# A change to a kernel

A Trainium2 kernel in raw Bass. Each change is traced through the code before it is run; then its result is given, and at the end why.

## The inputs

From the reference program:

~~~python
D_MODEL = 1024
BATCH = 1
SEQ = 256
DEPTH = 2
CTX_LEN = 256
GRID_W = 64
POOL_WIDTH = 512
POOL_WINDOWS = (2, 4, 8, 16)
POOL_GROUPS = len(POOL_WINDOWS)
POOL_GC = POOL_WIDTH // POOL_GROUPS
N_HEADS = 4
HEAD_DIM = 64
V_DIM = 2 * HEAD_DIM
QK_WIDTH = N_HEADS * 2 * HEAD_DIM
ATTN_WIDTH = N_HEADS * V_DIM
MIX_WIDTH = POOL_WIDTH + ATTN_WIDTH
IN_WIDTH = POOL_WIDTH + 2 * QK_WIDTH + ATTN_WIDTH
ROT_AXIS = HEAD_DIM // 2
ROPE_BASE = 10000.0
D_FF = 4 * D_MODEL
Q_BLOCK = 128
N_ADA = 6
EPS = 1e-6
N_EVEN = (DEPTH + 1) // 2
N_ODD = DEPTH // 2
A_HEADS = 8
A_HEAD_DIM = 64
A_WIDTH = A_HEADS * A_HEAD_DIM
MOBA_BLOCK = 256
MOBA_TOPK = 3
Q_CHUNK = 64
ROPE_THETA = 10000.0
B_HEADS = 8
B_HEAD_K = 32
B_HEAD_V = 64
B_KEY_WIDTH = B_HEADS * B_HEAD_K
B_VAL_WIDTH = B_HEADS * B_HEAD_V
GLA_GATE_RANK = 16
GLA_GATE_NORM = 16.0
GLA_CHUNK = 64
MIX_WIDTH_2 = A_WIDTH + B_VAL_WIDTH
EVEN_PROJ = 3 * A_WIDTH + 2 * B_KEY_WIDTH + B_VAL_WIDTH + GLA_GATE_RANK + B_VAL_WIDTH
def setup_inputs(seed=0):
    out = dict(first_inputs(seed))
    for name, value in second_inputs(seed + 1).items():
        if name != "x":
            out[name + "_2"] = value
    return out
def setup_inputs(seed=0):
    import zlib
    import numpy as np
    out = dict(_drawn_inputs(seed))
    spreads = {}
    factors = {'g_mix': 3.302,
     'lam_q2': 2.757,
     'lam_k2': 3.224,
     'g_subln': 4.524,
     'ffn_norm_g_2': 5.909,
     'final_norm_g_2': 22.885,
     'ev_gla_norm_g_2': 3.064,
     'od_b_a_2': 200.0,
     'od_b_x_2': 200.0,
     'od_w_in_2': 26.432,
     'od_conv_w_2': 27.096,
     'od_conv_b_2': 64.0,
     'od_w_a_2': 64.0,
     'od_w_x_2': 64.0,
     'od_lambda_2': 64.0,
     'od_w_out_2': 26.504,
     'ffn_conv_b_2': 3.389}
    for name, (base, spread) in spreads.items():
        noise = np.random.default_rng([zlib.crc32(name.encode()), seed]).standard_normal(out[name].shape)
        drawn = base * np.exp(spread * noise) if base else spread * noise
        out[name] = __import__('jax').numpy.asarray(drawn.astype(out[name].dtype))
    for name, factor in factors.items():
        out[name] = (out[name] * factor).astype(out[name].dtype)
    return out
~~~

## The kernel

This version passes the check below. Parts that the changes do not touch are left out, as marked.

~~~python
import concourse.bass as bass
from concourse import mybir
from contextlib import ExitStack
import math
import numpy as np
F32 = mybir.dt.float32
F32R = mybir.dt.float32r
I32 = mybir.dt.int32
ALU = mybir.AluOpType
ACT = mybir.ActivationFunctionType
AX_X = mybir.AxisListType.X
P = 128
D = 1024
KT = D // P
SEQ = 256
ALLT = 2 * SEQ
# ... lines 17 to 20 left out
N_WOUT = [8, 52]
# ... lines 22 to 60 left out
def build_program(nc, w_stream, w_ada, x_in, vec_in, cst_in, pool_mats, gla_masks, w_pool, w_gk, w_gk2,
                  out):
    ctx = ExitStack()
    with ctx:
        base = (nc.sbuf_base + 31) // 32 * 32
        top = [base]
        def place(name, shape, dt=F32, at=None):
            size = 4
            for d in shape[1:]:
                size *= d
            if at is None:
                at = top[0]
                top[0] += size
            return nc.alloc_sbuf_tensor_at(name, shape, dt, offset=at)
        x = place("x", [P, KT, ALLT])
        h_hi = place("h_hi", [P, KT, ALLT], F32R)
        h_lo = place("h_lo", [P, KT, ALLT], F32R)
        g_base = top[0]
        g_hi = place("g_hi", [P, KT, ALLT], F32R)
        g_lo = place("g_lo", [P, KT, ALLT], F32R)
# ... lines 81 to 85 left out
        acc2 = place("acc2", [P, 2, ALLT])
        a_base = top[0]
        sq = place("sq", [P, 2, 2, ALLT])
# ... lines 89 to 92 left out
        wp = place("wp", [P, 2, 4, P])
# ... lines 94 to 98 left out
        KB = 1024
        ada_r = [place(f"ada_r{i}", [P, KT * CH], at=r_base + 8 * i * KB) for i in range(4)]
        ada_g = [place(f"ada_g{i}", [P, KT * CH], at=g_base + 8 * i * KB) for i in range(4)]
        qT = place("qT", [P, 4, ALLT], at=r_base)
        kT = place("kT", [P, 4, ALLT], at=r_base + 8 * KB)
        v_tok = place("v_tok", [P, 4, 512], at=r_base + 16 * KB)
        u_tok = place("u_tok", [P, 4, 512], at=r_base + 24 * KB)
        h_raw = place("h_raw", [P, 2, ALLT], at=r_base + 18 * KB)
        relu = place("relu", [P, 2, 2, ALLT], at=r_base + 16 * KB)
        relu2 = place("relu2", [P, 2, ALLT], at=r_base + 24 * KB)
# ... lines 109 to 127 left out
        xr = place("xr", [P, KT, SEQ], at=r_base + 8 * KB)
        rg_r = place("rg_r", [P, KT, SEQ], at=r_base + 16 * KB)
        rg_i = place("rg_i", [P, KT, SEQ], at=r_base + 24 * KB)
        prob = place("prob", [P, 2, 2, 512], at=g_base)
        wgt = place("wgt", [P, 2, 512], at=g_base + 8 * KB)
# ... lines 133 to 139 stand in the diff
        y_out = place("y_out", [P, KT, SEQ], at=g_base)
        a_p = place("a_p", [P, 2, 4, SEQ], at=g_base)
        a_pT = place("a_pT", [P, 2, 4, P], at=g_base + 8 * KB)
        a_o = place("a_o", [P, 2, SEQ], at=g_base + 12 * KB)
        attn = place("attn", [P, 4, 2, 2, P], at=g_base)
        attnX = place("attnX", [P, 4, 2, P], at=g_base + 8 * KB)
        dec = place("dec", [P, 2, 2, SEQ], at=g_base + 16 * KB)
        gq = place("gq", [P, 2, 2, SEQ], at=g_base + 24 * KB)
        gk = place("gk", [P, 2, 2, SEQ], at=g_base + 28 * KB)
        b_o = place("b_o", [P, 512], at=g_base + 20 * KB)
        b_sq = place("b_sq", [P, 512], at=g_base + 22 * KB)
        b_raw = place("b_raw", [P, 4, P], at=g_base + 12 * KB)
        gl_e = place("gl_e", [P, 2, SEQ], at=g_base + 12 * KB)
        gl_z = place("gl_z", [P, 2, SEQ], at=g_base + 14 * KB)
        gmask = place("gmask", [P, 8, P], I32, at=a_base)
        xr_hi = place("xr_hi", [P, KT, SEQ], F32R, at=g_base)
        xr_lo = place("xr_lo", [P, KT, SEQ], F32R, at=g_base + 8 * KB)
        rg_a = place("rg_a", [P, KT, SEQ], at=g_base + 16 * KB)
        rg_t = place("rg_t", [P, KT, SEQ], at=g_base + 24 * KB)
        ps = ctx.enter_context(nc.psum_tensor("ps", [P, 8, 512], F32))
# ... lines 160 to 170 left out
        pool_in, glam_in, gk_in = sem("pool_in"), sem("glam_in"), sem("gk_in")
# ... lines 172 to 177 left out
        py_done, py_copied, po_done, po_hi, po_lo = (
            sem("py_done"), sem("py_copied"), sem("po_done"), sem("po_hi"), sem("po_lo"))
        scores, nmax, exps, wgt_ready, wgtT_done, wgtT_copied, pv_done = (
            sem("scores"), sem("nmax"), sem("exps"), sem("wgt_ready"), sem("wgtT_done"), sem("wgtT_copied"),
# ... lines 182 to 208 left out
        def V(name, i=0, n=1):
            return vec[:, VEC[name] + i:VEC[name] + i + n]
        def C(name, n=256):
            return cst[:, CST[name]:CST[name] + n]
        ones, ident, causal = C("ones", P), C("ident", P), C("causal", P)
# ... lines 214 to 217 left out
        S_EPS, S_STD, S_RS, S_MAX, S_Z, S_R, S_NLAM, S_GS = 0, 1, 5, 9, 25, 33, 41, 43
        S_SQRT, S_LE, S_LAMP, S_OSS, S_OSTD, S_ORS = 45, 49, 53, 64, 80, 96
        def sm(c, n=1):
            return small[:, c:c + n]
        S2 = place("small2", [P, 64])
        assert top[0] <= nc.sbuf_usable_end, top[0]
        NORMS = [("mod", 0, 0, ALLT), ("mod", 0, 1, ALLT), ("mod", 1, 0, ALLT), ("mod", 1, 1, SEQ),
# ... lines 225 to 228 left out
        G0 = {"mlp0": 0, "mlp1": 32, "ffn0": 64, "od": 88, "ffn1": 96}
        X_AT = [0, 12, 44, 56, 88, 88, 104, 140, 154, 190]
        MOBA = {("S", 0): 0, ("S", 1): 3, ("S", 2): 6, ("S", 3): 9}
        for _u in range(4):
            MOBA["T", _u], MOBA["V", _u], MOBA["O", _u] = (MOBA["S", _u] + _d for _d in (2, 3, 4))
# ... lines 234 to 239 stand in the diff
        def _(sp):
            sp.dma_start(vec[:, :], vec_in).then_inc(vec_in_s, 16)
            for i in range(ADA_START):
                if i == 4:
                    sp.dma_start(x[:, :, :], x_in).then_inc(x_in_s, 16)
# ... lines 245 to 262 left out
        def _(pool):
            pool.memset(sm(S_EPS), EPS).then_inc(eps_set, 1)
            pool.memset(c_win[:, :, :], 0.0).then_inc(c_zero, 1)
            pool.dma_start(cst[:, :], cst_in).then_inc(cst_in_s, 16)
            for i in range(ADA_WIN):
                pool.wait_ge(ada_done, ADA_START + i - 1 if i >= 2 else 5 + i)
                pool.dma_start(ada_g[i % 2][:, :], w_ada[ADA_START + i]).then_inc(ada_win_in[i % 2], 16)
                if i == 1:
                    pool.wait_ge(ada_done, ADA_START)
                    pool.dma_start(wp[:, :, :, :], w_pool).then_inc(pool_in, 16)
                    pool.dma_start(pmat[:, :, :, :], pool_mats).then_inc(pool_in, 16)
# ... lines 274 to 279 left out
            pool.dma_start(pmat[:, :, :, :], pool_mats).then_inc(pool_in, 16)
# ... lines 281 to 286 left out
        def _(pe):
            mm = nc.tensor.matmul
# ... lines 289 to 294 left out
            def gemm_f(n, hi, lo, cols, ready, at=same, bank=None, free=None, middle=None):
                start_chunk(n, at, free)
                s = n % 2
                bank = 2 * s if bank is None else bank
                for k in range(KT):
                    if k == KT // 2:
                        pe.wait_ge(lo_ready, at(n + 1))
                        if middle is not None:
                            middle()
                    if ready is not None:
                        pe.wait_ge(ready[0], at_of(ready, at)(k + 1))
                    for m in range(2):
                        o = ps[:, bank + m, 0:cols.stop - cols.start]
                        wh, wl = w_hi[:, s, k, m * P:(m + 1) * P], w_lo[:, s, k, m * P:(m + 1) * P]
                        mm(o, wh, hi[:, k, cols], start=(k == 0), stop=False)
                        mm(o, wh, lo[:, k, cols], start=False, stop=False)
                        last = mm(o, wl, hi[:, k, cols], start=False, stop=(k == KT - 1))
                    if k == KT // 2 - 1:
                        last.then_inc(half_used, 1)
                last.then_inc(gemm_done, 1)
            def gemm_f_pair(n, hi, lo, cols, ready, at=same, free=(None, None), early=KT - 2,
                            middle=None):
                def part(n, ks):
                    s = n % 2
                    for k in ks:
                        if k == KT // 2:
                            pe.wait_ge(lo_ready, at(n + 1))
                        if ready is not None:
                            pe.wait_ge(ready[0], at_of(ready, at)(k + 1))
                        for m in range(2):
                            o = ps[:, 2 * s + m, 0:cols.stop - cols.start]
                            wh, wl = w_hi[:, s, k, m * P:(m + 1) * P], w_lo[:, s, k, m * P:(m + 1) * P]
                            mm(o, wh, hi[:, k, cols], start=(k == 0), stop=False)
                            mm(o, wh, lo[:, k, cols], start=False, stop=False)
                            last = mm(o, wl, hi[:, k, cols], start=False, stop=(k == KT - 1))
                        if k == KT // 2 - 1:
                            last.then_inc(half_used, 1)
                    return last
                for c in range(2):
                    start_chunk(n + c, at, free[c])
                    part(n + c, range(early))
                if middle is not None:
                    middle()
                for c in range(2):
                    part(n + c, range(early, KT)).then_inc(gemm_done, 1)
            def gemm_1(n, middle):
# ... lines 341 to 343 left out
                for m in range(2):
                    for k in range(KT):
                        o = ps[:, s, m * SEQ:(m + 1) * SEQ]
                        wh, wl = w_hi[:, s, k, m * P:(m + 1) * P], w_lo[:, s, k, m * P:(m + 1) * P]
                        mm(o, wh, h_hi[:, k, 0:SEQ], start=(k == 0), stop=False)
                        mm(o, wh, h_lo[:, k, 0:SEQ], start=False, stop=False)
                        last = mm(o, wl, h_hi[:, k, 0:SEQ], start=False, stop=(k == KT - 1))
                        if m and k == KT // 2 - 1:
                            last.then_inc(half_used, 1)
                    if m == 0:
                        middle()
# ... lines 355 to 359 left out
            def gemm_t(n, tiles, ready=None, bank=None, free=None, middle=None):
# ... lines 361 to 364 left out
                bank = 2 * s if bank is None else bank
                for i in range(tiles):
                    o = ps[:, bank + i // 2, (i % 2) * CH:(i % 2 + 1) * CH]
                    t = slice(i * P, (i + 1) * P)
                    for k in range(KT):
                        if i == 0 and k == KT // 2:
                            pe.wait_ge(lo_ready, n + 1)
                        mm(o, h_hi[:, k, t], w_hi[:, s, k, :], start=(k == 0), stop=False)
                        mm(o, h_lo[:, k, t], w_hi[:, s, k, :], start=False, stop=False)
                        last = mm(o, h_hi[:, k, t], w_lo[:, s, k, :], start=False, stop=(k == KT - 1))
                        if i == tiles - 1 and k == KT // 2 - 1:
                            last.then_inc(half_used, 1)
                    if i == 0 and middle is not None:
                        middle()
                last.then_inc(gemm_done, 1)
            def ada_chunk(i, group, weights, landed, count):
# ... lines 381 to 383 left out
                for k in range(KT):
                    j = k % 4
                    last = mm(ps[32 * j:32 * j + 32, 7, 0:CH], c_win[:, k, C_ZERO - 2 * i:C_ZERO - 2 * i + 32],
# ... lines 387 to 389 left out
            def ada_columns(group, n, it=None):
                pe.wait_ge(rows_ready, group + 1 if it is None else it + (group + 1))
                pe.wait_ge(ada_ready, group if it is None else it + group)
                for half in range(2):
                    last = mm(ps[:, 6, half * 2 * n:(half + 1) * 2 * n], rows[:, half * P:(half + 1) * P],
                              cst[:, CST["sel"]:CST["sel"] + 2 * n], start=True, stop=True)
                last.then_inc(col_done, 1)
            def norm_sums(k):
# ... lines 398 to 400 left out
                for j in range(nt):
                    for i, part in enumerate((acc2[:, 0], sq[:, 1, 0], sq[:, 1, 1])):
                        last = mm(ps[:, 4, j:j + 1], part[:, j * P:(j + 1) * P], ones[:, 0:1], start=(i == 0), stop=(i == 2))
                last.then_inc(ss_done, 1)
            def norm_broadcast(k):
                nt = NORMS[k][3] // P
                pe.wait_ge(diag_ready, k + 1)
                mm(ps[:, 5, 0:nt * P], ones, diag[:, 0:nt, :], start=True, stop=True).then_inc(rbc_ready, 1)
# ... lines 409 to 442 stand in the diff
                    u, kb = u0 + i, (ALLT - units[i][2]) // P
                    pe.wait_ge(wgt_ready, u + 1)
                    if i:
                        pe.wait_ge(wgtT_copied, u)
                    for b in range(kb):
                        last = nc.tensor.transpose(ps[:, 0, b * P:(b + 1) * P], wgt[:, u % 2, b * P:(b + 1) * P], ident)
                    last.then_inc(wgtT_done, 1)
                def values(i):
                    qt, hd, k0 = units[i]
                    u, kb = u0 + i, (ALLT - k0) // P
                    pe.wait_ge(wgtT_copied, u + 1)
                    if hd == 0 and i >= 4:
                        pe.wait_ge(o_copied, q0 + i // 4)
                    for b in range(kb):
                        last = mm(ps[:, 1, hd * P:(hd + 1) * P], wgtT[:, u % 2, b * P:(b + 1) * P],
                                  v_tok[:, k0 // P + b, hd * P:(hd + 1) * P], start=(b == 0), stop=(b == kb - 1))
                    last.then_inc(pv_done, 1)
# ... lines 460 to 475 stand in the diff
                        outputs(q0 + q)
                    pe.wait_ge(olo_ready, q0 + len(units) // 4)
                pe.wait_ge(o_copied, q0 + len(units) // 4)
                return finish
            pe.wait_ge(c_ready, 1)
            for n in range(ADA_START):
# ... lines 482 to 484 left out
                if n == 1:
                    pe.wait_ge(cst_in_s, 16)
                    pe.wait_ge(lam_prod, 1)
                    mm(ps[:, 0, 0:4], ones, small[:, S_LAMP:S_LAMP + 4], start=True, stop=True).then_inc(lam_sum, 1)
# ... lines 489 to 493 left out
            for l in range(2):
                n0 = N_WIN[l]
                hr = (h_ready, H0[f"win{l}"])
                for c in range(8):
                    n = n0 + c
                    if c < 4:
                        width = ALLT if l == 0 or c >= 2 else SEQ
                        gemm_f(n, h_hi, h_lo, slice(0, width), hr if c == 0 else None)
# ... lines 502 to 504 left out
                        if c in (2, 4, 6):
                            ada_columns(1 + c // 2, 4)
                        for m in range(2):
                            ada_chunk(2 * (c % 2) + m, 2 + c // 2, ada_g[m], ada_win_in[m], 16 * (c + 1))
                if l == 0:
# ... lines 510 to 528 stand in the diff
                    def ada_next(i):
                        if l == 0:
                            ada_chunk(i, it + 6, ada_r[i % 2], ada_mlp_in[i % 2], it * 48 + 16 * (i // 2 + 1))
                    for c in range(8):
                        n = N_MLP[l] + c
                        if c < 4:
                            gemm_f(n, h_hi, h_lo, width, (h_ready, H0[f"mlp{l}"]) if c == 0 else None, at)
                            ada_next(c)
                        elif c == 4:
                            gemm_f_pair(n, g_hi, g_lo, width, (g_ready, G0[f"mlp{l}"], 8, it), at)
                            ada_next(4)
                        elif c > 5:
                            gemm_f(n, g_hi, g_lo, width, None, at)
# ... lines 542 to 547 left out
            def moba(step, u):
                qt, hh, B = u // 2, u % 2, 2 + 3 * (u % 2)
                if step == "S":
# ... lines 551 to 555 left out
                    for j in range(4):
                        r = slice(64 * (j % 2), 64 * (j % 2) + 64)
                        last = mm(ps[:, B + j % 2, j // 2 * SEQ:j // 2 * SEQ + (qt + 1) * P],
                                  aq[r, 2 * hh + j // 2, qt * P:(qt + 1) * P], ak[r, 2 * hh + j // 2, 0:(qt + 1) * P],
                                  start=True, stop=True)
                    last.then_inc(m_scores, 1)
                elif step == "T":
                    pe.wait_ge(m_exp, u + 1)
                    for kb in range(qt + 1):
                        for j in range(4):
                            last = nc.tensor.transpose(ps[:, B + kb, j * P:(j + 1) * P], a_p[:, u % 2, j, kb * P:(kb + 1) * P],
                                                       ident)
                    last.then_inc(m_T, 1)
                elif step == "V":
                    pe.wait_ge(m_Tc, u + 1)
                    for j in range(4):
                        hd = 4 * hh + j
                        for kb in range(qt + 1):
                            last = mm(ps[:, B + 2, j * 64:(j + 1) * 64], a_pT[:, kb, j, :], av[:, kb, hd * 64:(hd + 1) * 64],
                                      start=(kb == 0), stop=(kb == qt))
                    last.then_inc(m_pv, 1)
                else:
                    pe.wait_ge(m_o, u + 1)
                    for i in range(2):
                        last = nc.tensor.transpose(ps[:, B + 2, SEQ + i * P:SEQ + (i + 1) * P], a_o[:, u % 2, i * P:(i + 1) * P],
                                                   ident)
# ... lines 582 to 585 left out
            for c in range(12):
                n = N_EV + c
                if c == 0:
                    gemm_f(n, h_hi, h_lo, slice(0, SEQ), (h_ready, H0["ev"]), bank=2)
                    pe.wait_ge(wgk_lo_ready, 1)
                    for k in range(KT):
                        mm(ps[0:16, 6, 0:SEQ], wgk_hi[:, k, :], h_hi[:, k, 0:SEQ], start=(k == 0), stop=False)
                        mm(ps[0:16, 6, 0:SEQ], wgk_hi[:, k, :], h_lo[:, k, 0:SEQ], start=False, stop=False)
                        last = mm(ps[0:16, 6, 0:SEQ], wgk_lo[:, k, :], h_hi[:, k, 0:SEQ], start=False, stop=(k == KT - 1))
# ... lines 595 to 659 left out
            for w in range(2):
# ... lines 661 to 667 left out
                for b in range(4):
                    for m in range(2):
                        o = ps[:, 4 * (1 - w) + b, m * SEQ:(m + 1) * SEQ]
                        for kk in range(2):
                            k = 2 * b + kk
                            wh, wl = w_hi[:, s, k, m * P:(m + 1) * P], w_lo[:, s, k, m * P:(m + 1) * P]
                            mm(o, wh, xr_hi[:, k, :], start=(kk == 0), stop=False)
                            mm(o, wh, xr_lo[:, k, :], start=False, stop=False)
                            last = mm(o, wl, xr_hi[:, k, :], start=False, stop=(kk == 1))
# ... lines 677 to 679 left out
            for n in N_GATE[1:]:
                if n == N_GATE[2]:
                    pe.wait_ge(sig_i, 2)
                gemm_f(n, h_hi, h_lo, slice(0, SEQ), None)
            gemm_f_pair(N_ODOUT, xr_hi, xr_lo, slice(0, SEQ), (rg_ylo, 0), early=KT // 2)
            for c in (2, 3):
                gemm_f(N_ODOUT + c, xr_hi, xr_lo, slice(0, SEQ), None)
# ... lines 687 to 690 left out
        def _(act):
# ... lines 692 to 695 left out
            def split_hi(n, at=same, it=None, per=0, parts=(0, 1)):
# ... lines 697 to 699 left out
                for part in parts:
# ... lines 701 to 704 left out
                    k = slice(part * KT // 2, (part + 1) * KT // 2)
                    A(w_hi[:, n % 2, k, :].rearrange("p k n -> p (k n)"), w_raw[:, n % 4, k.start * CH:k.stop * CH], ACT.Copy)\
# ... lines 707 to 715 left out
            def norm_root(k):
                w = NORMS[k][3]
                A(sm(S_SQRT), sm(S_EPS), ACT.Sqrt)
                act.wait_ge(ss_done, k + 1)
                A(small[:, S_STD:S_STD + w // P], ps[:, 4, 0:w // P], ACT.Sqrt, bias=sm(S_EPS), scale=1.0 / D)\
# ... lines 721 to 726 left out
            def norm_split(k):
                mode, p1, p2, w = NORMS[k]
                if H_NORM[k] is not None:
                    for t in range(KT):
                        n = KT * H_NORM[k] + t
                        act.wait_ge(norm_raw, n + 1)
                        if mode == "gain":
                            last = A(h_hi[:, t, 0:w], h_raw[:, t % 2, 0:w], ACT.Copy)
                        else:
                            for s in range(w // SEQ):
# ... lines 737 to 755 stand in the diff
                    act.wait_ge(nmax, u + 1)
# ... lines 757 to 763 stand in the diff
                    u, w = u0 + i, ALLT - units[i][2]
                    act.wait_ge(wgtT_done, u + 1)
                    A(wgtT[:, u % 2, 0:w], ps[:, 0, 0:w], ACT.Copy).then_inc(wgtT_copied, 1)
                def copy_o(q):
                    act.wait_ge(pv_done, u0 + 4 * (q - q0 + 1))
                    A(o_raw[:, q - q0, :], ps[:, 1, :], ACT.Copy).then_inc(o_copied, 1)
                def o_squares(q):
                    act.wait_ge(o_copied, q + 1)
                    if q > q0:
                        act.wait_ge(oss_ready, q)
                    A(o_sq[:, :], o_raw[:, q - q0, :], ACT.Square).then_inc(osq_ready, 1)
# ... lines 775 to 791 stand in the diff
                o_squares(q0 + nq - 1)
                A(sm(S_SQRT), sm(S_EPS), ACT.Sqrt)
                act.wait_ge(oss_ready, q0 + nq)
                A(small[:, S_OSTD:S_OSTD + 4 * nq], small[:, S_OSS:S_OSS + 4 * nq], ACT.Sqrt, bias=sm(S_EPS), scale=1.0 / P)\
                    .then_inc(ostd_ready, 1)
                for q in range(nq):
                    out_hi(q0 + q)
# ... lines 799 to 801 left out
            A(c_win[:, :, C_ZERO:C_ZERO + 2], V("c", 0, 16).rearrange("p (k s) -> p k s", s=2), ACT.Silu).then_inc(c_ready, 1)
            act.wait_ge(lam_sum, 1)
            A(sm(S_LE, 4), ps[:, 0, 0:4], ACT.Exp).then_inc(lam_exp, 1)
# ... lines 805 to 807 left out
            norm_root(0)
            split_hi(0)
            split_hi(1, parts=(0,))
            norm_split(0)
            split_hi(1, parts=(1,))
# ... lines 813 to 822 stand in the diff
                    if c < 3:
                        split_hi(n + 2, parts=(1,))
                    squares(2 * l + 1, c, n)
                norm(2 * l + 1, lambda: split_hi(N_MLP[l] + 1, parts=(1,)))
                w = ALLT if l == 0 else SEQ
# ... lines 828 to 858 left out
            def moba(step, u):
                qt, hh, B = u // 2, u % 2, 2 + 3 * (u % 2)
                if step == "S":
                    act.wait_ge(m_max, u + 1)
                    for j in range(4):
                        last = A(a_p[:, u % 2, j, 0:(qt + 1) * P], ps[:, B + j % 2, j // 2 * SEQ:j // 2 * SEQ + (qt + 1) * P],
                                 ACT.Exp, bias=sm(S_MAX + 4 * (u % 2) + 2 * (j % 2) + j // 2), scale=0.125,
                                 accum_out=sm(S_Z + 4 * (u % 2) + j))
                    last.then_inc(m_exp, 1)
                elif step == "T":
# ... lines 869 to 871 left out
                    A(a_pT[:, 0:qt + 1, :, :].rearrange("p k h t -> p k (h t)"), ps[:, B:B + qt + 1, :], ACT.Copy)\
                        .then_inc(m_Tc, 1)
                elif step == "O":
                    act.wait_ge(m_oT, u + 1)
                    t = slice(SEQ + qt * P, SEQ + (qt + 1) * P)
                    A(h_hi[:, 2 * hh:2 * hh + 2, t], ps[:, B + 2, SEQ:2 * SEQ].rearrange("p (i t) -> p i t", i=2), ACT.Copy)\
                        .then_inc(m_hi, 1)
            def decays(lv):
# ... lines 880 to 883 left out
                A(d, d, ACT.Exp, scale=-1.0 / 32).then_inc(l_dec, 1)
            act.wait_ge(gk_in, 32)
            A(wgk_hi[:, :, :], wgk[:, :, :], ACT.Copy).then_inc(wgk_hi_ready, 1)
            for c in range(12):
# ... lines 888 to 892 left out
                if c == 0:
                    act.wait_ge(gk_done, 1)
                    A(gkT[:, :], ps[0:16, 6, 0:SEQ], ACT.Copy).then_inc(gk_copied, 1)
                if c == 2:
# ... lines 897 to 899 left out
                    A(gl_e[:, :, :], gl_e[:, :, :], ACT.Exp, scale=-1.0).then_inc(e_ready, 1)
# ... lines 901 to 917 left out
            for t in range(2):
                act.wait_ge(b_rawr, t + 1)
                A(h_hi[:, 4:8, SEQ + t * P:SEQ + (t + 1) * P], b_raw[:, :, :], ACT.Copy).then_inc(b_hi, 1)
# ... lines 921 to 926 left out
            def ffn(l):
                def body(it, third):
# ... lines 929 to 933 left out
                    for c in range(12):
# ... lines 935 to 941 left out
                        if c < 8:
                            p = c % 2
                            act.wait_ge(gemm_done, at(n + 1))
                            for m in range(2):
                                o = 32 * p + 2 * (c // 2) + m
                                last = A(conv_y[:, p, m, :], ps[:, 2 * (n % 2) + m, 0:SEQ], ACT.Identity,
                                         scale=conv_w[:, o + 16:o + 17], bias=conv_w[:, o + 24:o + 25])
# ... lines 949 to 953 left out
                        if c < 8 and c % 2:
# ... lines 955 to 957 left out
                            A(g_hi[:, c - 1:c + 1, 0:SEQ], ffn_p[:, :, :], ACT.Copy).then_inc(prod_hi, 1)
# ... lines 959 to 963 left out
            A(S2[:, 0:8], V("lam_od", 0, 8), ACT.Abs).then_inc(lam_e, 1)
            act.wait_ge(lam_e, 1)
            A(S2[:, 0:8], S2[:, 0:8], ACT.Exp, scale=-1.0).then_inc(lam_e, 1)
            for c in range(4):
# ... lines 968 to 977 left out
                A(xr_hi[:, 2 * c:2 * c + 2, :], xr[:, 2 * c:2 * c + 2, :], ACT.Copy).then_inc(xc_hi, 1)
# ... lines 979 to 1005 left out
            def y_hi(i):
                act.wait_ge(rg_y, i + 1)
                A(xr_hi[:, RG_TILES[i], :], rg_r[:, RG_TILES[i], :], ACT.Copy).then_inc(rg_yhi, 1)
# ... lines 1009 to 1027 left out
        def _(dve):
            TT, TS, STT, CP = nc.vector.tensor_tensor, nc.vector.tensor_scalar, nc.vector.scalar_tensor_tensor, nc.vector.tensor_copy
# ... lines 1030 to 1052 left out
            def norm_diagonal(k):
# ... lines 1054 to 1057 left out
                TT(diag[:, 0:nt, :], bc(ident, nt), bcl(small[:, S_RS:S_RS + nt], P), ALU.mult).then_inc(diag_ready, 1)
# ... lines 1059 to 1063 left out
            def norm_apply(k):
                mode, p1, p2, w = NORMS[k]
                dve.wait_ge(rbc_ready, k + 1)
                if mode in ("x", "out"):
                    dst, done = (x, x_final) if mode == "x" else (y_out, out_ready)
                    for t in range(KT):
                        STT(dst[:, t, 0:w], x[:, t, 0:w], V(p1, t), ps[:, 5, 0:w], ALU.mult, ALU.mult).then_inc(done, 1)
                    return
                h0 = KT * H_NORM[k]
                def lo(t):
                    dve.wait_ge(norm_hi, h0 + t + 1)
                    if mode == "gain":
                        last = TT(h_lo[:, t, 0:w], h_raw[:, t % 2, 0:w], h_hi[:, t, 0:w].bitcast(F32), ALU.subtract)
                    else:
                        for s in range(w // SEQ):
                            c = slice(s * SEQ, (s + 1) * SEQ)
                            last = STT(h_lo[:, t, c], h_raw[:, t % 2, c], ada[:, p1, 24 * p2 + t, s:s + 1],
                                       h_hi[:, t, c].bitcast(F32), ALU.add, ALU.subtract)
                    last.then_inc(h_ready, 1)
                for t in range(KT):
                    if t >= 2:
                        dve.wait_ge(h_ready, h0 + t - 1)
                    if mode == "gain":
                        STT(h_raw[:, t % 2, 0:w], x[:, t, 0:w], V(p1, t), ps[:, 5, 0:w], ALU.mult, ALU.mult)\
                            .then_inc(norm_raw, 1)
                    else:
                        for s in range(w // SEQ):
                            c = slice(s * SEQ, (s + 1) * SEQ)
                            last = STT(h_raw[:, t % 2, c], x[:, t, c], mod[:, p1, p2, t, s:s + 1], ps[:, 5, c], ALU.mult,
# ... lines 1093 to 1111 left out
            def ada_mod(l, which):
                own.step(TS(mod[:, l, which, :, :], ada[:, l, 8 + 24 * which:16 + 24 * which, :], 1.0, None, ALU.add))
                own.join()
                return TT(mod[:, l, which, :, :], mod[:, l, which, :, :], bcl(V(("g_mix", "g_mlp")[which] + str(l), 0, 8), 2),
                          ALU.mult)
            def rope(dst, c, b, cos, sin, tmp, width, src=None):
# ... lines 1118 to 1120 left out
                for q in range(4):
                    f, t = slice(32 * q, 32 * q + 32), slice(32 * (q ^ 1), 32 * (q ^ 1) + 32)
                    last = TT(tmp[t, :, :], src[f], bc(sin[f, :], 2), ALU.mult)
                if width > SEQ:
                    last = CP(dst[:, 2 * c:2 * c + 2, SEQ:width], ps[:, b:b + 2, SEQ:width])
                return last
            def rope_add(dst, c, tmp, n):
# ... lines 1128 to 1146 stand in the diff
                def weights(i):
                    u, w = u0 + i, ALLT - units[i][2]
                    dve.wait_ge(exps, u + 1)
                    if u:
                        dve.wait_ge(wgt_ready, u)
                    own.step(nc.vector.reciprocal(small[:, S_R:S_R + 2], small[:, S_Z + 2 * (u % 2):S_Z + 2 * (u % 2) + 2]))
                    own.join()
                    own.step(TT(sm(S_R + 1), sm(S_R + 1), sm(S_NLAM + l), ALU.mult))
                    if i >= 2:
                        dve.wait_ge(wgtT_done, u - 1)
                    own.step(TS(wgt[:, u % 2, 0:w], prob[:, u % 2, 0, 0:w], sm(S_R), None, ALU.mult))
                    own.join()
                    STT(wgt[:, u % 2, 0:w], prob[:, u % 2, 1, 0:w], sm(S_R + 1), wgt[:, u % 2, 0:w], ALU.mult, ALU.add)\
                        .then_inc(wgt_ready, 1)
                def o_sums(q):
                    dve.wait_ge(osq_ready, q + 1)
                    c = S_OSS + 4 * (q - q0)
                    nc.vector.tensor_reduce(small[:, c:c + 4], o_sq[:, :].rearrange("p (h d) -> p h d", h=4), AX_X, ALU.add)\
                        .then_inc(oss_ready, 1)
                def normed(q):
                    if q - q0 >= 2:
                        dve.wait_ge(oT_done, q - 1)
                    c = S_ORS + 4 * (q - q0)
                    TT(o_n[:, q % 2, :].rearrange("p (h d) -> p h d", h=4), o_raw[:, q - q0, :].rearrange("p (h d) -> p h d", h=4),
                       bcl(small[:, c:c + 4], P), ALU.mult).then_inc(on_ready, 1)
                def out_lo(q):
# ... lines 1173 to 1190 stand in the diff
                own.join()
                normed(q0)
                for q in range(nq):
                    if q + 1 < nq:
                        normed(q0 + q + 1)
                    out_lo(q0 + q)
            def gated(n, tile0, l, part, at=same):
                dve.wait_ge(gemm_done, at(n + 1))
                for m in range(2):
                    for s in range(2 - l):
                        c = slice(s * SEQ, (s + 1) * SEQ)
                        t = tile0 + m
                        last = STT(x[:, t, c], ps[:, tile0 % 4 + m, c], ada[:, l, part + t, s:s + 1], x[:, t, c],
                                   ALU.mult, ALU.add)
                last.then_inc(psum_free, 1)
            def added(n, tile0, at=same):
                dve.wait_ge(gemm_done, at(n + 1))
                t = slice(tile0, tile0 + 2)
                TT(x[:, t, 0:SEQ], ps[:, 2 * (n % 2):2 * (n % 2) + 2, 0:SEQ], x[:, t, 0:SEQ], ALU.add).then_inc(psum_free, 1)
            dve.wait_ge(vec_in_s, 16)
            for l in range(2):
                last = TT(small[:, S_LAMP + 2 * l:S_LAMP + 2 * l + 2], V(f"lam{l}", 0, 2), V(f"lam{l}", 2, 2), ALU.mult)
            last.then_inc(lam_prod, 1)
            dve.wait_ge(lam_exp, 1)
            for l in range(2):
                own.step(TT(sm(S_NLAM + l), sm(S_LE + 2 * l + 1), sm(S_LE + 2 * l), ALU.subtract))
                own.step(TS(sm(S_GS + l), V(f"g_sub{l}"), 1.0 - LAM_INIT[l], None, ALU.mult))
                own.join()
                own.step(TS(sm(S_NLAM + l), sm(S_NLAM + l), -LAM_INIT[l], None, ALU.add))
# ... lines 1220 to 1234 left out
            for l in range(2):
                cos, sin = C("cos"), C("sin")
                for c in range(8):
# ... lines 1238 to 1241 left out
                    if c < 4:
                        dst = (qT, kT)[c // 2]
                        rope(dst, c % 2, b, cos, sin, rope_tmp, ALLT if l == 0 or c >= 2 else SEQ).then_inc(psum_free, 1)
                        rope_add(dst, c % 2, rope_tmp, n)
                    else:
                        dst = (v_tok, u_tok)[c // 2 - 2]
# ... lines 1248 to 1250 left out
                    split_lo(n + 2, parts=(1,))
                    if l == 0:
                        if c in (2, 4, 6):
                            ada_columns(0, 1 + c // 2, 4, 8 + 4 * c)
                        if c % 2:
# ... lines 1256 to 1265 stand in the diff
                    split_lo(n + 2, parts=(0,))
                    gated(n, 2 * c, l, 16)
                    if c < 3:
                        split_lo(n + 2, parts=(1,))
                    if c:
# ... lines 1271 to 1276 left out
                w = ALLT if l == 0 else SEQ
                per = 8
                def quarter(it, q):
                    def at(n):
                        return n + per * q if it is None else it * per + n
                    for c in range(8):
# ... lines 1283 to 1285 left out
                        if c < 4:
# ... lines 1287 to 1295 left out
                            TT(g_lo[:, 2 * c:2 * c + 2, 0:w], relu2[:, :, 0:w], g_hi[:, 2 * c:2 * c + 2, 0:w].bitcast(F32),
                               ALU.subtract).then_inc(g_ready, 2)
# ... lines 1298 to 1325 left out
            def moba(step, u):
                qt, hh, B, m4 = u // 2, u % 2, 2 + 3 * (u % 2), 4 * (u % 2)
                t = slice(SEQ + qt * P, SEQ + (qt + 1) * P)
                if step == "S":
                    dve.wait_ge(m_scores, u + 1)
                    s4 = ps[:, B:B + 2, :].rearrange("p b (c x) -> p b c x", c=2)
                    for b in range(2):
                        d = s4[:, b, :, qt * P:(qt + 1) * P]
# ... lines 1334 to 1347 left out
                elif step == "O":
                    dve.wait_ge(m_hi, u + 1)
                    TT(h_lo[:, 2 * hh:2 * hh + 2, t], ps[:, B + 2, SEQ:2 * SEQ].rearrange("p (i t) -> p i t", i=2),
                       h_hi[:, 2 * hh:2 * hh + 2, t].bitcast(F32), ALU.subtract).then_inc(m_lo, 1)
# ... lines 1352 to 1365 left out
            TT(wgk_lo[:, :, :], wgk[:, :, :], wgk_hi[:, :, :].bitcast(F32), ALU.subtract).then_inc(wgk_lo_ready, 1)
# ... lines 1367 to 1442 left out
            for t in range(2):
# ... lines 1444 to 1451 left out
                TT(h_lo[:, 4:8, c], b_raw[:, :, :], h_hi[:, 4:8, c].bitcast(F32), ALU.subtract).then_inc(b_lo, 1)
# ... lines 1453 to 1460 left out
            def ffn(l):
                def body(it, third):
# ... lines 1463 to 1471 left out
                    for c in range(12):
# ... lines 1473 to 1494 left out
                        if c < 8 and c % 2:
# ... lines 1496 to 1498 left out
                            TT(g_lo[:, c - 1:c + 1, 0:SEQ], ffn_p[:, :, :], g_hi[:, c - 1:c + 1, 0:SEQ].bitcast(F32),
                               ALU.subtract).then_inc(g_ready, 2)
# ... lines 1501 to 1525 left out
            for c in range(4):
# ... lines 1527 to 1543 left out
                TT(xr_lo[:, t, :], xr[:, t, :], xr_hi[:, t, :].bitcast(F32), ALU.subtract).then_inc(g_ready, 2)
# ... lines 1545 to 1551 left out
            def decay(half):
# ... lines 1553 to 1556 left out
                STT(rg_t[:, t, :], rg_r[:, t, :], 1.0, rg_t[:, t, :], ALU.add, ALU.mult).then_inc(rg_s, 1)
# ... lines 1558 to 1570 left out
            def y_lo(i):
                dve.wait_ge(rg_yhi, i + 1)
                t = RG_TILES[i]
                TT(xr_lo[:, t, :], rg_r[:, t, :], xr_hi[:, t, :].bitcast(F32), ALU.subtract).then_inc(rg_ylo, t.stop - t.start)
# ... lines 1575 to 1727 left out
~~~

## The check

Each version is built for the chip and then run in the instruction-level simulator with its race detector on. The run must end, and the outputs must be finite and agree with the reference within bounds. A version can fail by a data race, a semaphore race, a deadlock, NaN or inf, wrong values, a read of memory that it has not written, or a refusal by the build. The simulator fills memory that was never written with NaN and refuses most reads of bytes that still belong to an earlier tile.

## Change 1, to the kernel above

~~~diff
--- before.py
+++ after.py
@@ -133,7 +133,7 @@
         wgtT = place("wgtT", [P, 2, 512], at=g_base + 12 * KB)
         o_sq = place("o_sq", [P, 512], at=g_base + 16 * KB)
         o_n = place("o_n", [P, 2, 512], at=g_base + 18 * KB)
-        o_raw = place("o_raw", [P, 4, 512], at=g_base + 24 * KB)
+        o_raw = place("o_raw", [P, 4, 512], at=a_base)
         rope_tmp = place("rope_tmp", [P, 2, SEQ], at=g_base + 20 * KB)
         pool_y = place("pool_y", [P, 2, SEQ], at=g_base + 22 * KB)
         pmat = place("pmat", [P, 2, 4, SEQ], at=g_base + 24 * KB)
@@ -234,6 +234,9 @@
         def moba_steps(c, end):
             slot = 2 * (c - 6) + 2 + end if c >= 6 else c - 4 if end else None
             return sorted((step for step, at in MOBA.items() if at == slot), key=lambda step: step[1])
+        UNITS = [[(qt, hd, 0 if qt < 2 else SEQ) for qt in range(4) for hd in range(4)],
+                 [(qt, hd, 0) for qt in range(2) for hd in range(4)]]
+        POOLS = [[(g, s) for g in range(4) for s in range(2)], [(g, 0) for g in range(4)]]
         RG_TILES = [slice(0, 4), slice(4, 6), slice(6, 8)]
         block = ctx.enter_context(nc.Block())
         @block.sync
@@ -409,34 +412,27 @@
             def norm(k):
                 norm_sums(k)
                 norm_broadcast(k)
-            def pooling(streams, m0, bank):
-                def mix_out(m, g):
-                    pe.wait_ge(py_copied, m + 1)
-                    if m - m0 >= 2:
-                        pe.wait_ge(po_lo, m - 1)
-                    mm(ps[:, bank + m % 2, 0:SEQ], wp[:, m0 // 8, g, :], pool_y[:, m % 2, :], start=True, stop=True)\
-                        .then_inc(po_done, 1)
-                todo = [(g, s) for g in range(4) for s in range(streams)]
-                for i, (g, s) in enumerate(todo):
-                    m = m0 + i
-                    if i >= 2:
-                        pe.wait_ge(py_copied, m - 1)
-                    for t in range(2):
-                        last = mm(ps[:, m % 2, 0:SEQ], u_tok[:, 2 * s + t, g * P:(g + 1) * P], pmat[:, t, g, :],
-                                  start=(t == 0), stop=(t == 1))
-                    last.then_inc(py_done, 1)
-                    if i:
-                        mix_out(m - 1, todo[i - 1][0])
-                mix_out(m0 + len(todo) - 1, todo[-1][0])
-            def attention(units, u0, q0, pool):
+            def pool_mean(m, g, s):
+                if m:
+                    pe.wait_ge(py_copied, m)
+                for t in range(2):
+                    last = mm(ps[:, 6, 0:SEQ], u_tok[:, 2 * s + t, g * P:(g + 1) * P], pmat[:, t, g, :],
+                              start=(t == 0), stop=(t == 1))
+                last.then_inc(py_done, 1)
+            def pool_mix(m, g, s):
+                pe.wait_ge(py_copied, m + 1)
+                if m:
+                    pe.wait_ge(po_lo, m)
+                mm(ps[:, 7, 0:SEQ], wp[:, m // 8, g, :], pool_y[:, m % 2, :], start=True, stop=True).then_inc(po_done, 1)
+            def attention(units, u0, q0, pools, m0):
                 def score(i):
                     qt, hd, k0 = units[i]
                     u = u0 + i
-                    if i >= 3:
-                        pe.wait_ge(exps, u - 2)
+                    if i >= 2:
+                        pe.wait_ge(exps, u - 1)
                     for a in range(2):
                         r = slice(64 * a, 64 * a + 64)
-                        last = mm(ps[:, 2 + 2 * (u % 3) + a, 0:ALLT - k0], qT[r, hd, qt * P:(qt + 1) * P],
+                        last = mm(ps[:, 2 + 2 * (u % 2) + a, 0:ALLT - k0], qT[r, hd, qt * P:(qt + 1) * P],
                                   kT[r, hd, k0:ALLT], start=True, stop=True)
                     last.then_inc(scores, 1)
                 def transposes(i):
@@ -460,16 +456,19 @@
                 def outputs(q):
                     pe.wait_ge(on_ready, q + 1)
                     for hd in range(4):
-                        last = nc.tensor.transpose(ps[:, 2 + q - q0, hd * P:(hd + 1) * P], o_n[:, q % 2, hd * P:(hd + 1) * P], ident)
+                        last = nc.tensor.transpose(ps[:, 4 + q - q0, hd * P:(hd + 1) * P], o_n[:, q % 2, hd * P:(hd + 1) * P], ident)
                     last.then_inc(oT_done, 1)
                 score(0)
                 score(1)
-                pool()
-                score(2)
                 for i in range(len(units)):
+                    m = m0 + i // 2
+                    if i % 2 == 0:
+                        pool_mean(m, *pools[i // 2])
+                    if i + 2 < len(units):
+                        score(i + 2)
                     transposes(i)
-                    if i + 3 < len(units):
-                        score(i + 3)
+                    if i % 2:
+                        pool_mix(m, *pools[i // 2])
                     values(i)
                 def finish():
                     for q in range(len(units) // 4):
@@ -510,19 +509,14 @@
                     ada_columns(5, 4)
                 pe.wait_ge(psum_free, n0 + 8)
                 pe.wait_ge(ada_ready, 6 + 4 * l)
-                def pool():
-                    pe.wait_ge(pool_in, 32 + 16 * l)
-                    pooling(2 - l, 8 * l, (6, 2)[l])
-                    pe.wait_ge(po_lo, 8 + 4 * l)
-                if l == 0:
-                    finish = attention([(qt, hd, 0 if qt < 2 else SEQ) for qt in range(4) for hd in range(4)], 0, 0, pool)
-                else:
-                    finish = attention([(qt, hd, 0) for qt in range(2) for hd in range(4)], 16, 4, pool)
-                for c in range(4):
-                    n = N_WOUT[l] + c
-                    gemm_f(n, h_hi, h_lo, slice(0, ALLT if l == 0 else SEQ), None, middle=finish if c == 0 else None)
+                pe.wait_ge(pool_in, 32 + 16 * l)
+                finish = attention(UNITS[l], 16 * l, 4 * l, POOLS[l], 8 * l)
+                width = slice(0, ALLT if l == 0 else SEQ)
+                pe.wait_ge(po_lo, 8 + 4 * l)
+                gemm_f_pair(N_WOUT[l], h_hi, h_lo, width, None, early=KT // 2, middle=finish)
+                for c in (2, 3):
+                    gemm_f(N_WOUT[l] + c, h_hi, h_lo, width, None)
                 norm(2 * l + 1)
-                width = slice(0, ALLT if l == 0 else SEQ)
                 with pe.Fori(0, 4) as it:
                     def at(n):
                         return it * 8 + n
@@ -737,19 +731,12 @@
                                 c = slice(s * SEQ, (s + 1) * SEQ)
                                 last = A(h_hi[:, t, c], h_raw[:, t % 2, c], ACT.Identity, bias=ada[:, p1, 24 * p2 + t, s:s + 1])
                         last.then_inc(norm_hi, 1)
-            def pooling(streams, m0, l):
-                todo = [(g, s) for g in range(4) for s in range(streams)]
-                def scaled(m, g, s):
-                    act.wait_ge(po_done, m + 1)
-                    A(h_hi[:, g, s * SEQ:(s + 1) * SEQ], ps[:, (6, 2)[l] + m % 2, 0:SEQ], ACT.Copy, scale=V(f"s_pool{l}", g))\
-                        .then_inc(po_hi, 1)
-                for i, (g, s) in enumerate(todo):
-                    m = m0 + i
-                    act.wait_ge(py_done, m + 1)
-                    A(pool_y[:, m % 2, :], ps[:, m % 2, 0:SEQ], ACT.Copy).then_inc(py_copied, 1)
-                    if i:
-                        scaled(m - 1, *todo[i - 1])
-                scaled(m0 + len(todo) - 1, *todo[-1])
+            def pool_mean(m):
+                act.wait_ge(py_done, m + 1)
+                A(pool_y[:, m % 2, :], ps[:, 6, 0:SEQ], ACT.Copy).then_inc(py_copied, 1)
+            def pool_scaled(m, l, g, s):
+                act.wait_ge(po_done, m + 1)
+                A(h_hi[:, g, s * SEQ:(s + 1) * SEQ], ps[:, 7, 0:SEQ], ACT.Copy, scale=V(f"s_pool{l}", g)).then_inc(po_hi, 1)
             def attention(units, u0, q0, l):
                 def exponentials(i):
                     u, w = u0 + i, ALLT - units[i][2]
@@ -757,7 +744,7 @@
                     if i >= 2:
                         act.wait_ge(wgt_ready, u - 1)
                     for a in range(2):
-                        last = A(prob[:, u % 2, a, 0:w], ps[:, 2 + 2 * (u % 3) + a, 0:w], ACT.Exp,
+                        last = A(prob[:, u % 2, a, 0:w], ps[:, 2 + 2 * (u % 2) + a, 0:w], ACT.Exp,
                                  bias=sm(S_MAX + 2 * (u % 4) + a), scale=0.125, accum_out=sm(S_Z + 2 * (u % 2) + a))
                     last.then_inc(exps, 1)
                 def copyT(i):
@@ -775,17 +762,21 @@
                 def out_hi(q):
                     act.wait_ge(oT_done, q + 1)
                     qt = units[4 * (q - q0)][0]
-                    A(h_hi[:, 4:8, qt * P:(qt + 1) * P], ps[:, 2 + q - q0, :].rearrange("p (h t) -> p h t", h=4), ACT.Copy,
+                    A(h_hi[:, 4:8, qt * P:(qt + 1) * P], ps[:, 4 + q - q0, :].rearrange("p (h t) -> p h t", h=4), ACT.Copy,
                       scale=small[:, S_GS + l:S_GS + l + 1]).then_inc(ohi_ready, 1)
                 nq = len(units) // 4
                 exponentials(0)
-                pooling(2 - l, 8 * l, l)
                 for i in range(len(units)):
+                    m = 8 * l + i // 2
+                    if i % 2 == 0:
+                        pool_mean(m)
                     if i + 1 < len(units):
                         exponentials(i + 1)
                     if i >= 4 and i % 4 == 0:
                         copy_o(q0 + i // 4 - 1)
                     copyT(i)
+                    if i % 2:
+                        pool_scaled(m, l, *POOLS[l][i // 2])
                     if i >= 4 and i % 4 == 0:
                         o_squares(q0 + i // 4 - 1)
                 copy_o(q0 + nq - 1)
@@ -813,10 +804,7 @@
             for l in range(2):
                 for n in range(N_WIN[l], N_WIN[l] + 8):
                     split_hi(n + 2)
-                if l == 0:
-                    attention([(qt, hd, 0 if qt < 2 else SEQ) for qt in range(4) for hd in range(4)], 0, 0, l)
-                else:
-                    attention([(qt, hd, 0) for qt in range(2) for hd in range(4)], 16, 4, l)
+                attention(UNITS[l], 16 * l, 4 * l, l)
                 for c in range(4):
                     n = N_WOUT[l] + c
                     split_hi(n + 2, parts=(0,))
@@ -1128,19 +1116,16 @@
                 dve.wait_ge(psum_free, n + 1)
                 d = dst[:, 2 * c:2 * c + 2, 0:SEQ]
                 own.step(TT(d, d, tmp[:, :, :], ALU.add))
-            def pooling(streams, m0, l):
-                todo = [(g, s) for g in range(4) for s in range(streams)]
-                for i, (g, s) in enumerate(todo):
-                    m = m0 + i
-                    dve.wait_ge(po_hi, m + 1)
-                    c = slice(s * SEQ, (s + 1) * SEQ)
-                    STT(h_lo[:, g, c], ps[:, (6, 2)[l] + m % 2, 0:SEQ], V(f"s_pool{l}", g), h_hi[:, g, c].bitcast(F32),
-                        ALU.mult, ALU.subtract).then_inc(po_lo, 1)
+            def pool_lo(m, l, g, s):
+                dve.wait_ge(po_hi, m + 1)
+                c = slice(s * SEQ, (s + 1) * SEQ)
+                STT(h_lo[:, g, c], ps[:, 7, 0:SEQ], V(f"s_pool{l}", g), h_hi[:, g, c].bitcast(F32), ALU.mult, ALU.subtract)\
+                    .then_inc(po_lo, 1)
             def attention(units, u0, q0, l):
                 def maxima(i):
                     u, k0 = u0 + i, units[i][2]
                     dve.wait_ge(scores, u + 1)
-                    b, c = 2 + 2 * (u % 3), S_MAX + 2 * (u % 4)
+                    b, c = 2 + 2 * (u % 2), S_MAX + 2 * (u % 4)
                     own.step(nc.vector.tensor_reduce(small[:, c:c + 2], ps[:, b:b + 2, 0:ALLT - k0], AX_X, ALU.max))
                     own.join()
                     TS(small[:, c:c + 2], small[:, c:c + 2], -0.125, None, ALU.mult).then_inc(nmax, 1)
@@ -1173,18 +1158,20 @@
                     dve.wait_ge(ohi_ready, q + 1)
                     qt = units[4 * (q - q0)][0]
                     t = slice(qt * P, (qt + 1) * P)
-                    STT(h_lo[:, 4:8, t], ps[:, 2 + q - q0, :].rearrange("p (h t) -> p h t", h=4), sm(S_GS + l),
+                    STT(h_lo[:, 4:8, t], ps[:, 4 + q - q0, :].rearrange("p (h t) -> p h t", h=4), sm(S_GS + l),
                         h_hi[:, 4:8, t].bitcast(F32), ALU.mult, ALU.subtract).then_inc(olo_ready, 1)
                 nq = len(units) // 4
                 maxima(0)
                 maxima(1)
-                pooling(2 - l, 8 * l, l)
                 for i in range(len(units)):
                     weights(i)
                     if i + 2 < len(units):
                         maxima(i + 2)
+                    if i and i % 2 == 0:
+                        pool_lo(8 * l + i // 2 - 1, l, *POOLS[l][i // 2 - 1])
                     if i >= 4 and i % 4 == 1:
                         o_sums(q0 + i // 4 - 1)
+                pool_lo(8 * l + len(units) // 2 - 1, l, *POOLS[l][-1])
                 o_sums(q0 + nq - 1)
                 dve.wait_ge(ostd_ready, l + 1)
                 own.step(nc.vector.reciprocal(small[:, S_ORS:S_ORS + 4 * nq], small[:, S_OSTD:S_OSTD + 4 * nq]))
@@ -1256,10 +1243,7 @@
                             ada_rows(ADA_START + 2 * (c + 1))
                 if l == 0:
                     ada_columns(0, 5, 4, 40)
-                if l == 0:
-                    attention([(qt, hd, 0 if qt < 2 else SEQ) for qt in range(4) for hd in range(4)], 0, 0, l)
-                else:
-                    attention([(qt, hd, 0) for qt in range(2) for hd in range(4)], 16, 4, l)
+                attention(UNITS[l], 16 * l, 4 * l, l)
                 dve.wait_ge(ada_ready, 6 + 4 * l)
                 for c in range(4):
                     n = N_WOUT[l] + c
~~~

### Trace

1. Hunks in order.
 - `o_raw` moves from `g_base + 24 KB` to `a_base`.
 - `UNITS` and `POOLS` are added.
 - PE: `pooling` becomes `pool_mean` (bank 6) and `pool_mix` (bank 7). Scores use banks `2 + 2 * (u % 2) + a`, with wait `exps >= u - 1`.
 - PE: `outputs` move to bank `4 + q - q0`, and pool work is interleaved with the units.
 - PE: the first two output chunks become `gemm_f_pair(..., early=KT // 2, middle=finish)`, and `width` is set earlier.
 - ACT: `pool_mean` and `pool_scaled` are interleaved, and the banks change to match.
 - DVE: `pool_lo` is interleaved, with the same bank changes and the new call form.

2. SBUF for `o_raw`. Size is 4·512·4 = 8192 bytes. `sq` at `a_base` is 2·2·512·4 = 8192 bytes, so `o_raw` covers exactly `sq` and not the later `wp`, which pool work still reads. Does `sq` hold live data during attention? The preceding norm's reader is PE `norm_sums`, which signals `ss_done`; ACT waits on it in `norm_root` before writing the h that feeds the projection. Hence `copy_o` on ACT comes after.
 - After attention, is `sq` rewritten before `normed` reads `o_raw`? `normed` signals `on_ready`, `outputs` waits for it, and the pair's `gemm_done` follows `finish`. `gated` waits for `gemm_done`, and the squares need x after `gated`. Ordered.
 - `gmask` also lies at `a_base`. Its load line is left out, but it belongs to the later even block.

3. Why the move matters: `pmat` at `g_base + 24 KB` is 8 KB and is now read through unit 14, while `copy_o` first writes at i = 4. With `o_raw` gone, the others in g are prob 0–8, wgt 8–12, wgtT 12–16, o_sq 16–18, o_n 18–22, pool_y 22–24 and pmat 24–32 KB. No overlap among those live.

4. Pool indices. Layer 0 has 16 units and 8 pools: m = 0..7. Layer 1 has 8 units and 4 pools: m = 8..11. `wp[:, m // 8]` gives 0, then 1, equal to the old `m0 // 8`. The order of (g, s) is unchanged. For m = 8, `py_copied >= 8` and `po_lo >= 8` both hold from layer 0.

5. Bank 6. `pool_mean(m)` waits `py_copied >= m`, so ACT has read m-1. The first use in layer 0 follows `ada_columns(5, 4)` in bank 6; `pe.wait_ge(ada_ready, 6 + 4 * l)` orders its DVE reader. In layer 1 the same wait is for 10. Bank 7 held the ada rows, which `ada_columns` takes through `rows_ready`; the same wait closes it.
 - Bank 7 reuse: `pool_mix(m)` waits `po_lo >= m`. `pool_lo(m-1)` itself waited `po_hi >= m`, so both readers are finished. ACT and DVE read bank 7 one after the other, never together.

6. `pool_y[m % 2]`. ACT overwrites slot 0 at m = 2 after `py_done >= 3`. The old reader, mix(0), signalled `po_done` 1, awaited in `pool_scaled(0)` earlier on ACT. Closed.

7. Score banks. Units 0 and 1 take 2,3 and 4,5. Score(2) reuses 2,3 and waits `exps >= 1`, and exponentials(0) waited `nmax >= 1`, which comes after the joined reduce. At u = 15 the wait is `exps >= 14`, unit 13, same parity. Layer 1 starts u = 16 in banks 2,3 and 17 in 4,5; `psum_free` at n0 + 8 covers the projections, and bank 5's norm readers fed those projections. No conflict.

8. Can the interleave deadlock? Trip i = 0:
 - PE: mean(0), score(2) (`exps >= 1`), transposes(0) (`wgt_ready >= 1`), values(0).
 - ACT: exponentials(0), copy mean(0), exponentials(1) (`nmax >= 2`), copyT(0).
 - DVE: maxima(0), maxima(1), weights(0), maxima(2). All advance.

 Trip i = 1: PE score(3), transposes(1), mix(0), values(1). ACT exponentials(2), copyT(1), scaled(0). DVE weights(1), maxima(3). PE mix comes before values, ACT copyT before scaled; copyT needs only transposes, so there is no cycle.

 Trip i = 4: PE mean(2) needs `py_copied` 2, given by ACT at i = 2. PE values(4) needs `o_copied` 1. ACT copy_o(0) needs `pv_done` 4 from values(3), then does copyT(4). DVE weights(4), maxima(6), then `pool_lo(1)` needs `po_hi` 2 from ACT trip 3. PE mix(2) at i = 5 needs `po_lo` 2, just given. `o_sums(0)` at i = 5 needs the ACT squares of trip 4.

 Trip i = 15: mix(7) needs `po_lo` 7, from DVE trip 14. scaled(7) follows copyT(15), and the trailing `pool_lo(7)` needs `po_hi` 8. It precedes the last `o_sums`, and ACT does not need that sum before scaled(7). Layer 1 ends likewise with `po_lo` 12.

9. Writes of h during attention. `pool_scaled` and `pool_lo` write h tiles 0..3. The QKV GEMMs that read h finished by `psum_free` n0 + 8. Before the pair, `pe.wait_ge(po_lo, 8 + 4 * l)` orders both parts.

10. The pair. N_WOUT = 8 and 52, both even: the chunks use banks 0,1 and 2,3. Bank 0 was last read by copyT (`wgtT_copied`), bank 1 by `copy_o` (`o_copied` awaited at the end of attention), and banks 2,3 by exponentials before those transposes. `outputs` use banks 4..7 (4,5 in layer 1), so the partial sums in 0..3 keep their has_written bits; the Trainium skill's PSUM page limits a first-matmul clear to its own bank. Bank 6 was released by `py_copied`, 7 by `po_lo`, and 4,5 by exps.
 - Early part: k = 0..3 reads only pool tiles. k = 4..7 runs after `finish`, which waits `olo_ready`.
 - `gated` reads `tile0 % 4 + m`: 0,1, 2,3, 0,1, 2,3, matching `2 * s + m`.

11. Does the pair starve for weights? The first half of chunk 9 must be split before `finish`. ACT runs `split_hi(n + 2)` through n = 7, giving 9 before attention; DVE's `split_lo(n + 2, parts=(1,))` at c = 7 does the same. `half_used` is signalled at k = 3 for both chunks and counts still rise by one per chunk. Part 0 of chunk 10 may overwrite slot 0's k 0..3 after count 9, when those reads are over. Part 1's release line is left out, but `gemm_done` still rises in order 9, 10. Body lines of `start_chunk` are left out as well; its default arguments are used by `gemm_f_pair` elsewhere, and chunk 9's banks were released before attention.

12. Reuse after the pair: chunk 10 takes banks 0,1 once gated(8) frees them. `norm` writes banks 4,5, whose last readers, `out_hi` and `out_lo`, ended before `finish` returned.

13. Weighing: no conflict, cycle or stale read appears in printed lines. The riskiest new access is `o_raw` over `sq`, closed by `on_ready` → `gemm_done` → `gated` and by `ss_done` beforehand; next is bank 7 reuse, closed by `po_lo >= m`. What remains is hidden DMA gating and other placements at `a_base`. A pass is forecast.

Verdict before the run: it passes the check (chance of passing: 85 in 100).

### Result

The version passed the check. It also gave the right result on a Trainium2 chip.

## Why change 1 passed

A near version failed with a data race:

~~~text
RaceCondition: Single-core race (core 0)
READ(h_lo_51) without proper synchronization with prior op WRITE(h_lo_51) which is DVE instruction #224, but this READ is only synchronized with DVE instructions through #223.
[cut]
~~~

From that version to this one:

~~~diff
--- before.py
+++ after.py
@@ -513,4 +513,5 @@
                 finish = attention(UNITS[l], 16 * l, 4 * l, POOLS[l], 8 * l)
                 width = slice(0, ALLT if l == 0 else SEQ)
+                pe.wait_ge(po_lo, 8 + 4 * l)
                 gemm_f_pair(N_WOUT[l], h_hi, h_lo, width, None, early=KT // 2, middle=finish)
                 for c in (2, 3):
~~~

The easiest place to break is the last pooled tile. `pool_mix(m)` waits `po_lo` only up to m, so inside attention PE reaches 7 for layer 0 and 11 for layer 1. The final `pool_lo` comes after DVE's unit loop, and nothing in PE's loop waits for it. The new `gemm_f_pair(..., early=KT // 2, middle=finish)` reads `h_hi` and `h_lo` tiles 0..3 for both chunks before `finish` runs. The wait on `olo_ready` inside `finish` therefore comes too late for these reads.

`pe.wait_ge(po_lo, 8 + 4 * l)` supplies the missing count, 8 or 12. Since `pool_lo` itself waits for `po_hi`, it also covers ACT's `h_hi` write.

The near version lacks exactly that line, and its message is an `h_lo` read not ordered after DVE #224, only through #223. That fits likely the trailing `pool_lo` as #224. #223 would be the last instruction of `weights`, whose `wgt_ready` PE awaits in `transposes`. The message names neither the layer nor the reading matmul. In the old kernel the same wait stood at the end of `pool()`. The rule, that a cross-engine read needs a wait covering the write, comes from the message and the code.

The trace in hindsight. The forecast was right. Step 9 decided it, with the wait on `po_lo` before both parts of the pair; step 8 had already counted mix(7) at 7 and the trailing `pool_lo(7)`, though neither joined the two into the missing eighth count. The recount of banks, pool indices, the 8192 bytes of `o_raw` and the trips at 0, 1, 4 and 15 agrees with the code. Steps 2 and 11 rested partly on left-out lines: the `gmask` load, the squares, `start_chunk` and the release of part 1. The pass settles those doubts for the simulator, and the right result on the chip agrees. The last step ranked `o_raw` and bank 7 above this wait, which the near version shows to be load-bearing.

To carry over. When a matmul is split so that an early part runs before the callback that used to follow all producers, compare the highest count waited inside the producer loop with the total number of increments. The last increment needs a wait that covers it before the early part.
